# A change to a kernel

A Trainium2 kernel in raw Bass. Each change is traced through the code before it is run; then its result is given, and at the end why.

## The inputs

From the reference program:

~~~python
D_MODEL = 2048
BATCH = 1
SEQ = 256
DEPTH = 2
N_A_LAYERS = DEPTH // 2
N_B_LAYERS = DEPTH - N_A_LAYERS
HEAD_DIM = 128
N_HEADS = D_MODEL // HEAD_DIM
DILATED_GROUPS = ((128, 1), (512, 4), (2048, 16))
N_GROUPS = len(DILATED_GROUPS)
ATTN_BLOCK = 128
CONV_WIDTH = 31
D_FF = 4 * D_MODEL
PLE_DIM = 256
ROPE_THETA = 10000.0
LN_EPS = 1e-5
DEEPNORM_ALPHA = (2 * DEPTH) ** 0.25
DEEPNORM_BETA = (8 * DEPTH) ** -0.25
kernel_name = "yoco_conformer_dilated_hybrid"
_drawn_inputs = setup_inputs
def setup_inputs(seed: int = 0) -> dict:
    key = jax.random.key(seed)
    ks = jax.random.split(key, 24)
    f32 = jnp.float32
    D = D_MODEL
    def w(k, shape, fan_in, scale=1.0):
        return jax.random.normal(k, shape, f32) * (fan_in ** -0.5) * scale
    def gain(k, shape):
        return 1.0 + 0.02 * jax.random.normal(k, shape, f32)
    def bias(k, shape):
        return 0.02 * jax.random.normal(k, shape, f32)
    x = jax.random.normal(ks[0], (BATCH, SEQ, D), f32)
    p = jax.random.normal(ks[1], (DEPTH, BATCH, SEQ, PLE_DIM), f32)
    offsets = jax.random.randint(ks[2], (BATCH, 1), 0, 1024, dtype=jnp.int32)
    positions = (jnp.arange(SEQ, dtype=jnp.int32)[None, :] + offsets).astype(jnp.int32)
    w_k = w(ks[10], (D, D), D)
    w_v = w(ks[11], (D, D), D, DEEPNORM_BETA)
    w_kv = jnp.concatenate([w_k, w_v], axis=-1)
    return {
        "x": x,
        "p": p,
        "positions": positions,
        "conv_w_in": w(ks[3], (N_A_LAYERS, D, 2 * D), D),
        "conv_b_in": bias(ks[4], (N_A_LAYERS, 2 * D)),
        "conv_dw": w(ks[5], (N_A_LAYERS, CONV_WIDTH, 1, D), CONV_WIDTH),
        "conv_dw_b": bias(ks[6], (N_A_LAYERS, D)),
        "conv_ln_g": gain(ks[7], (N_A_LAYERS, D)),
        "conv_ln_b": bias(ks[8], (N_A_LAYERS, D)),
        "conv_w_out": w(ks[9], (N_A_LAYERS, D, D), D, DEEPNORM_BETA),
        "kv_ln_g": gain(ks[12], (D,)),
        "kv_ln_b": bias(ks[13], (D,)),
        "w_kv": w_kv,
        "attn_w_q": w(ks[14], (N_B_LAYERS, D, N_GROUPS * D), D),
        "attn_w_o": w(ks[15], (N_B_LAYERS, D, D), D, DEEPNORM_BETA),
        "ln1_g": gain(ks[16], (DEPTH, D)),
        "ln1_b": bias(ks[17], (DEPTH, D)),
        "mlp_up": w(ks[18], (DEPTH, D, D_FF), D),
        "mlp_down": w(ks[19], (DEPTH, D_FF, D), D_FF, DEEPNORM_BETA),
        "ln2_g": gain(ks[20], (DEPTH, D)),
        "ln2_b": bias(ks[21], (DEPTH, D)),
        "ple_proj": w(ks[22], (DEPTH, PLE_DIM, D), PLE_DIM),
        "ple_gate": w(ks[23], (DEPTH, D, D), D),
    }
def setup_inputs(seed=0):
    import zlib
    import numpy as np
    out = dict(_drawn_inputs(seed))
    spreads = {}
    factors = {'conv_b_in': 8.0,
     'conv_dw_b': 7.144,
     'conv_ln_g': 8.0,
     'conv_ln_b': 8.0,
     'kv_ln_g': 8.0,
     'kv_ln_b': 8.0}
    for name, (base, spread) in spreads.items():
        noise = np.random.default_rng([zlib.crc32(name.encode()), seed]).standard_normal(out[name].shape)
        drawn = base * np.exp(spread * noise) if base else spread * noise
        out[name] = __import__('jax').numpy.asarray(drawn.astype(out[name].dtype))
    for name, factor in factors.items():
        out[name] = (out[name] * factor).astype(out[name].dtype)
    return out
~~~

## The kernel

This version passes the check below. Parts that the changes do not touch are left out, as marked.

~~~python
from contextlib import ExitStack
import numpy as np
import concourse.bass as bass
from concourse import mybir
F32 = mybir.dt.float32
F32R = mybir.dt.float32r
BF16 = mybir.dt.bfloat16
I32 = mybir.dt.int32
ALU = mybir.AluOpType
ACT = mybir.ActivationFunctionType
P = 128
D = 2048
T = 256
TT = T // P
KT = D // P
F = 4 * D
COLS = 512
CHUNKS = D // COLS
PIECES = 8
KP = KT // PIECES
RAW = 4
TAPS = 31
PAD = TAPS - 1
HD = 128
HALF = HD // 2
HEADS = D // HD
HPU = COLS // HD
WINDOWS = ((128, 1), (512, 4), (2048, 16))
G = len(WINDOWS)
# ... lines 30 to 33 left out
SCALE = float(HD) ** -0.5
MASKED = -3.0e38
KEYS = (P, T)
PARAMS = TAPS + 3
UNITS = dict(conv=8, conv_out=4, mlp0=32, proj0=0, gate0=4, kv=8, q=12, attn_out=4, mlp1=32, proj1=0, gate1=4)
UNIT, QUARTER, GROUP, HIGH, ROWS = {}, {}, {}, {}, {}
_u = _q = 0
for _s, _n in UNITS.items():
    UNIT[_s], QUARTER[_s] = _u, _q
    _u += _n
    _q += 2 * _n if _n else 1
NORMS = ("conv_ln", "ln1_0", "ln2_0", "kv_ln", "ln1_1", "ln2_1")
ALL = TT * CHUNKS
_g = _h = _r = 0
for _s, _n in (("x", ALL), ("conv_ln", ALL), ("ln1_0", ALL), ("p0", TT), ("mlp0", 4 * ALL), ("ln2_0", ALL),
               ("gate0", ALL), ("kv_ln", ALL), ("k", ALL), ("o", ALL), ("ln1_1", ALL), ("p1", TT),
               ("mlp1", 4 * ALL), ("ln2_1", ALL)):
    GROUP[_s], HIGH[_s], ROWS[_s] = _g, _h, _r
    _g += _n
    _h += _n if _s != "k" else 0
    _r += _n if _s in NORMS else 0
def taken(u, t):
    return TT * u + t + 1
# ... lines 57 to 65 stand in the diff
class Count:
    def __init__(self, engine, sem):
        self.engine, self.sem, self.n, self.off = engine, sem, 0, 0
    def mark(self, instruction):
        instruction.then_inc(self.sem, 1)
        self.n += 1
        return self.n
    def wait(self, value):
        self.engine.wait_ge(self.sem, self.off + value)
    def link(self, instruction):
        self.wait(self.mark(instruction))
    def enter(self, i, by):
        self.off, self.by, self.at = i * by, by, self.n
    def leave(self, rounds):
        assert self.n - self.at == self.by, (self.n - self.at, self.by)
        self.off, self.n = 0, self.at + self.by * rounds
def trunk(nc, A, out):
    with ExitStack() as ctx:
# ... lines 84 to 93 left out
        SPLIT = KT * T * 4
# ... lines 95 to 98 left out
        a_hi = at("a_hi", [P, KT, T], F32R, r_a)
        a_lo = at("a_lo", [P, KT, T], F32R, r_a + SPLIT)
        o_tok = at("o_tok", [P, TT, D], F32, r_a)
        q_t = at("q_t", [P, G, HPU, T], F32, r_a + SPLIT)
        q_rot = at("q_rot", [P, TT, COLS], F32, r_a + SPLIT + G * HPU * T * 4)
        r_b = region(2 * SPLIT)
        b_hi = at("b_hi", [P, KT, T], F32R, r_b)
        b_lo = at("b_lo", [P, KT, T], F32R, r_b + SPLIT)
# ... lines 107 to 109 left out
        mask_f = at("mask_f", [P, G * sum(KEYS)], F32, r_b + SPLIT)
# ... lines 111 to 113 left out
        k_t = at("k_t", [P, HEADS, T], F32, r_g)
        r_v = region(TT * D * 4)
        v_tok = at("v_tok", [P, TT, D], F32, r_v)
# ... lines 117 to 124 left out
        r_s = region(2 * G * sum(KEYS) * 4)
        s_tok = at("s_tok", [P, TT, COLS], F32, r_s)
        p_hi = at("p_hi", [P, PLE // P, T], F32R, r_s + 4096)
        p_lo = at("p_lo", [P, PLE // P, T], F32R, r_s + 6144)
        silu = at("silu", [P, 2, 4, P], F32, r_s)
        u_pad = at("u_pad", [P, 2, PAD + T], F32, r_s)
        sig = at("sig", [P, 2, T], F32, r_s + 2304)
        c_copy = at("c_copy", [P, 2, T], F32, r_s + 4352)
        taps = at("taps", [P, 2, PARAMS], F32, r_s + 6400)
        soft = at("soft", [P, 2, G * sum(KEYS)], F32, r_s)
        mask = at("mask", [P, G * sum(KEYS)], BF16, region(G * sum(KEYS) * 2))
        ident = small("ident", [P, P])
        cos_t = small("cos_t", [P, TT, HALF])
        sin_t = small("sin_t", [P, TT, HALF])
        nsin_t = small("nsin_t", [P, TT, HALF])
        r_rot = region(COLS * 4)
        rot_tmp = at("rot_tmp", [P, COLS], F32, r_rot)
        p_tok = at("p_tok", [P, TT, PLE], F32, r_rot)
        stats = small("stats", [P, TT, 8, 6])
        mean_var = small("mean_var", [P, TT, 2])
        std = small("std", [P, TT])
        rstd = small("rstd", [P, TT])
        row_max = small("row_max", [P, 2, TT])
        neg_max = small("neg_max", [P, 2, TT])
        row_sum = small("row_sum", [P, 2, TT])
        row_inv = small("row_inv", [P, 2, TT])
        eps = small("eps", [P, 1])
        assert place["at"] <= nc.sbuf_top, (place["at"], nc.sbuf_top)
        bank = ctx.enter_context(nc.psum_tensor("bank", [P, 8, COLS], F32))
        def pair(n):
            return bank[:, 2 * (n % 2):2 * (n % 2) + 2, :]
        def group_out(g):
# ... lines 157 to 163 stand in the diff
        hi_done = sem("hi_done")
        lo_done = sem("lo_done")
        used = sem("used")
        first_done = sem("first_done")
        tile_free = sem("tile_free")
        x_landed = [sem(f"x_landed{i}") for i in range(CHUNKS)]
        const_landed = sem("const_landed")
        rows_landed = sem("rows_landed")
        p_landed = sem("p_landed")
        gain_landed = sem("gain_landed")
        params_turned = sem("params_turned")
        params_done = sem("params_done")
        angles_done = sem("angles_done")
        sines_done = sem("sines_done")
        mask_done = sem("mask_done")
        rows_ready = sem("rows_ready")
        group_done = sem("group_done")
        group_hi = sem("group_hi")
# ... lines 182 to 196 left out
        q_turned = sem("q_turned")
        q_copied = sem("q_copied")
        scores_done = sem("scores_done")
        soft_ready = sem("soft_ready")
        exp_done = sem("exp_done")
        prob_done = sem("prob_done")
        prob_turned = sem("prob_turned")
        prob_copied = sem("prob_copied")
        o_done = sem("o_done")
        o_stored = sem("o_stored")
# ... lines 207 to 226 left out
        def seen(t, g=0):
            return G * sum(KEYS[:t]) + g * KEYS[t]
        def prob_t(b):
            return soft[:, b, seen(1, 1):seen(1, 1) + sum(KEYS)]
        block = ctx.enter_context(nc.Block())
        @block.sync
        def _(sp):
            def piece(source, q, e, first=False):
                dst = raw[:, e % RAW, :, :]
                if source.shape[1] != KP:
                    dst = dst.rearrange("p k (h n) -> p (k h) n", h=2)
                if not first:
                    sp.wait_ge(lo_done, 4 * q + e - (RAW - 1))
                sp.dma_start(dst, source).then_inc(landed[e % RAW], 16)
# ... lines 241 to 257 left out
            def conv_piece(i, e, first=False):
                rows_ = slice(2 * KP * (e // 2), 2 * KP * (e // 2 + 1))
                piece(w_in[:, rows_, bass.ds(i * (COLS // 2) + e % 2 * D, COLS // 2)], 2 * i, e, first)
            for e in range(PIECES):
                conv_piece(0, e, first=e < RAW)
# ... lines 263 to 269 left out
            with sp.Fori(0, BLOCKS) as i:
                for g in range(G):
                    unit(w_q, QUARTER["q"] + 2 * g + 2 * G * i, g * D + i * COLS)
# ... lines 273 to 278 left out
        def _(pool):
            pool.dma_start(ident[:, :], A["consts"][:, 0:P]).then_inc(const_landed, 16)
# ... lines 281 to 287 left out
            def load_gains(k):
                for dst, row in zip((gain, shift), norm_rows[k]):
                    pool.dma_start(dst[:, :], row.partition_broadcast(P)).then_inc(gain_landed, 16)
# ... lines 291 to 301 left out
            for k in range(1, len(NORMS)):
                if k == NORMS.index("ln1_1"):
                    pool.wait_ge(soft_ready, HEADS)
# ... lines 305 to 309 left out
        def _(act):
            step = Count(act, act_step)
            def split_hi(q, e, turned, first=False):
                slot = (e + turned) % PIECES
                act.wait_ge(landed[e % RAW], 16 * (q + e // RAW) + 16)
                if not first:
                    act.wait_ge(used, 4 * q + e - (PIECES - 1))
                nc.scalar.activation(w_hi[:, slot, :, :], raw[:, e % RAW, :, :], ACT.Copy).then_inc(hi_done, 1)
# ... lines 318 to 320 left out
            def group_to_hi(g, t, dst, kt, off=0, blocks=4):
                act.wait_ge(group_done, off + g + 1)
                nc.scalar.activation(dst[:, kt:kt + blocks, tile(t)], group_out(g)[:, 0:blocks, :], ACT.Copy).then_inc(group_hi, 1)
# ... lines 324 to 326 left out
            def norm_to_hi(k, t):
                for c in range(CHUNKS):
                    g = GROUP[NORMS[k]] + CHUNKS * t + c
                    if k == 0:
# ... lines 331 to 334 left out
                        nc.scalar.activation(a_hi[:, 4 * c:4 * c + 4, tile(t)], silu[:, g % 2, :, :], ACT.Copy).then_inc(group_hi, 1)
                    else:
                        group_to_hi(g, t, a_hi, 4 * c)
                    if NORMS[k].startswith("ln1"):
                        nc.scalar.activation(x_tok[:, t, chunk(c)], x_tok[:, t, chunk(c)], ACT.Copy, scale=ALPHA).then_inc(scaled, 1)
# ... lines 340 to 352 left out
            for c in range(CHUNKS):
                for t in range(TT):
                    group_to_hi(GROUP["x"] + TT * c + t, t, a_hi, 4 * c)
                split_hi(0, 2 * c, 0, first=True)
                split_hi(0, 2 * c + 1, 0, first=True)
            act.wait_ge(const_landed, 64)
            nc.scalar.activation(mask[:, :], mask_f[:, :], ACT.Copy).then_inc(mask_done, 1)
# ... lines 360 to 362 left out
            def conv_store(j, half):
                act.wait_ge(conv_turned, j + 1)
                nc.scalar.activation(v_tok[:, :, bass.ds(j * T, T)], bank[:, 6 + half, :].rearrange("p (t n) -> p t n", t=TT),
                                     ACT.Copy).then_inc(conv_stored, 1)
            def conv_copy(j, half, first=False):
                act.wait_ge(conv_done, 2 * j + 2)
                if not first:
                    act.wait_ge(conv_turned, j)
                nc.scalar.activation(c_copy[:, :, :], bank[:, 4 + half, :].rearrange("p (k t) -> p k t", t=T),
                                     ACT.Copy).then_inc(conv_copied, 1)
            def conv_unit(j, q, half, first=False, store=True):
# ... lines 374 to 378 left out
                if not first:
                    act.wait_ge(tile_free, TT * j)
                for k in range(2):
                    nc.scalar.activation(sig[:, k, :], pair(half)[:, k, T:2 * T], ACT.Sigmoid,
# ... lines 383 to 385 left out
            conv_unit(0, 0, 0, first=True, store=False)
            conv_unit(1, 2, 1, store=False)
            conv_copy(0, 0, first=True)
# ... lines 389 to 392 left out
            last = UNITS["conv"] - 1
            conv_store(last - 1, 0)
            conv_copy(last, 1)
            conv_store(last, 1)
# ... lines 397 to 405 left out
            def sums_done(u, q, t):
                if t == 0:
                    act.wait_ge(first_done, u - UNIT["conv_out"] + 1)
                else:
                    act.wait_ge(used, 4 * q + 8)
            def project(layer):
                proj = f"proj{layer}"
                for c in range(CHUNKS):
                    act.wait_ge(used, 4 * QUARTER[proj] + c + 1)
                    nc.scalar.activation(v_tok[:, :, chunk(c)], pair(c), ACT.Copy).then_inc(proj_stored, 1)
                for e in range(4):
                    split_hi(QUARTER[proj] + 2, e, parity(proj))
            def mlp(layer):
                stage = f"mlp{layer}"
                def slab(s, first=False, last=False):
                    for c in range(2 * CHUNKS):
                        q, u = QUARTER[stage] + 2 * c + 16 * s, UNIT[stage] + c + 8 * s
# ... lines 423 to 425 left out
                        def rectify(t):
                            sums_done(u, q, t)
                            nc.scalar.activation(s_tok[:, t, :], pair(UNIT[stage] + c)[:, t, :], ACT.Relu).then_inc(relu_done, 1)
                        if c < CHUNKS:
                            rectify(0)
                        if last and c == 2 * CHUNKS - 1:
# ... lines 432 to 434 left out
                        if first and c == 0:
# ... lines 436 to 440 left out
                slab(0, first=True)
                with act.Fori(1, F // D - 1) as s:
                    slab(s)
                slab(F // D - 1, last=True)
            def ple(layer):
                gate = f"gate{layer}"
                for c in range(CHUNKS):
                    q, u = QUARTER[gate] + 2 * c, UNIT[gate] + c
# ... lines 449 to 451 left out
                    def gate_tile(t):
# ... lines 453 to 458 left out
                        nc.scalar.activation(s_tok[:, t, :], pair(u)[:, t, :], ACT.Sigmoid).then_inc(gate_done, 1)
                        act.wait_ge(x_new, n + 1)
                        if layer == 0:
                            nc.scalar.activation(x_tok[:, t, chunk(c)], s_tok[:, t, :], ACT.Copy).then_inc(x_kept, 1)
# ... lines 463 to 466 left out
                    if layer == 0 and c == CHUNKS - 1:
                        last_unit(NORMS.index("kv_ln"), q, parity(gate), evacuate=gate_tile, extra=lambda: to_b(c))
                        return
                    more = range(PIECES) if c < CHUNKS - 1 else ()
                    gate_tile(0)
                    splits(q, parity(gate), more[0:7])
                    gate_tile(1)
                    splits(q, parity(gate), more[7:8])
            add_units("conv_out", NORMS.index("ln1_0"))
            mlp(0)
            ple(0)
            plain_units("kv", UNITS["kv"])
            def exps(h):
                act.wait_ge(soft_ready, h + 1)
                for t in range(TT):
                    s = soft[:, h % 2, seen(t):seen(t, G)]
                    nc.scalar.activation(s, s, ACT.Exp, bias=neg_max[:, h % 2, t:t + 1],
# ... lines 484 to 494 stand in the diff
                    h = HPU * (i - 1)
                    if i and gap in SCORES:
                        exps(h + SCORES[gap])
                    if i and gap in TURN_P:
                        copy_probs(h + TURN_P[gap])
                    if i and gap in PV:
# ... lines 501 to 508 stand in the diff
                for c in range(CHUNKS):
                    group_to_hi(GROUP["o"] + CHUNKS * t + c, t, b_hi, 4 * c)
            add_units("attn_out", NORMS.index("ln1_1"))
            mlp(1)
            ple(1)
        @block.vector
        def _(dve):
            step = Count(dve, dve_step)
            link, mark = step.link, step.mark
            def split_lo(q, e, turned):
                slot = (e + turned) % PIECES
                dve.wait_ge(hi_done, 4 * q + e + 1)
                nc.vector.tensor_tensor(w_lo[:, slot, :, :], raw[:, e % RAW, :, :], w_hi[:, slot, :, :],
                                        ALU.subtract).then_inc(lo_done, 1)
            def splits(q, turned, pieces):
                for e in pieces:
                    split_lo(q + 2, e, turned)
# ... lines 526 to 531 left out
            def norm(k, t, parts, src, dst, with_lo=True):
# ... lines 533 to 537 left out
                def centre(c):
                    return mark(nc.vector.scalar_tensor_tensor(dst[:, t, chunk(c)], src[:, t, chunk(c)], mean_var[:, t, 0:1],
                                                               gain[:, chunk(c)], ALU.subtract, ALU.mult))
                centred = centre(0)
                for c in range(CHUNKS):
                    after = centre(c + 1) if c + 1 < CHUNKS else None
                    step.wait(centred)
                    nc.vector.scalar_tensor_tensor(dst[:, t, chunk(c)], dst[:, t, chunk(c)], rstd[:, t:t + 1],
# ... lines 546 to 553 left out
            def last_unit(k, q, turned, evacuate, src, dst, extra=lambda: None, beside=None):
                evacuate(0)
                norm(k, 0, CHUNKS, src, dst, with_lo=False)
# ... lines 557 to 562 left out
                norm(k, 1, CHUNKS, src, dst, with_lo=beside is None)
# ... lines 564 to 567 left out
            def sums_done(u, q, t):
                if t == 0:
                    dve.wait_ge(first_done, u - UNIT["conv_out"] + 1)
                else:
                    dve.wait_ge(used, 4 * q + 8)
            mark(nc.vector.memset(eps[:, :], EPS))
            mark(nc.vector.memset(u_pad[:, :, 0:PAD], 0.0))
# ... lines 575 to 578 left out
            link(nc.vector.tensor_copy(params[:, :, 0:TAPS], bank[:, 4, 0:KT * TAPS].rearrange("p (c w) -> p c w", w=TAPS)))
            for n, r in ((TAPS, 2), (TAPS + 1, 0), (TAPS + 2, 1)):
                last = nc.vector.tensor_copy(params[:, :, n], bank[:, 5, r * KT:(r + 1) * KT])
            last.then_inc(params_done, 1)
# ... lines 583 to 592 left out
            for dst, quarter in ((for_cos, 0.25), (for_sin, 0.0)):
                link(nc.vector.tensor_scalar(turns[:, :, :], angle[:, :, :], 1.0 / two_pi, quarter, ALU.mult, ALU.add))
                link(nc.vector.tensor_scalar(turns[:, :, :], turns[:, :, :], magic, magic, ALU.add, ALU.subtract))
                link(nc.vector.scalar_tensor_tensor(dst[:, :, :], turns[:, :, :], -part1, angle[:, :, :], ALU.mult, ALU.add))
                link(nc.vector.scalar_tensor_tensor(dst[:, :, :], turns[:, :, :], -part2, dst[:, :, :], ALU.mult, ALU.add))
                link(nc.vector.scalar_tensor_tensor(dst[:, :, :], turns[:, :, :], -part3, dst[:, :, :], ALU.mult, ALU.add))
                link(nc.vector.tensor_scalar(dst[:, :, :], dst[:, :, :], quarter * two_pi, pi, ALU.add, ALU.min))
                n = nc.vector.tensor_scalar(dst[:, :, :], dst[:, :, :], -pi, None, ALU.max)
# ... lines 601 to 605 left out
            def conv_stats(j):
                dve.wait_ge(conv_stored, j + 1)
                for t in range(TT):
                    mark(nc.vector.bn_stats(stats[:, t, bass.ds(j, 1), :], v_tok[:, t, bass.ds(j * T, T)]))
            def conv_unit(j, half, first=False, second=False):
                if not first:
                    dve.wait_ge(conv_done, 2 * j)
                link(nc.vector.tensor_copy(taps[:, :, :], params[:, bass.ds(2 * j, 2), :]))
                for k in range(2):
                    dve.wait_ge(sig_done, 2 * j + k + 1)
                    n = nc.vector.scalar_tensor_tensor(u_pad[:, k, PAD:PAD + T], pair(half)[:, k, 0:T],
                                                       taps[:, k, TAPS + 1:TAPS + 2], sig[:, k, :], ALU.add, ALU.mult)
                    n.then_inc(tile_free, 1)
                dve.wait_ge(tile_free, TT * j + 2)
                if not (first or second):
                    dve.wait_ge(conv_copied, j - 1)
                marks = [None, None]
                for w in range(TAPS):
                    for k in range(2):
                        acc = bank[:, 4 + half, k * T:(k + 1) * T]
                        u = u_pad[:, k, w:w + T]
# ... lines 627 to 631 left out
                        if w < TAPS - 1:
                            marks[k] = mark(n)
                        else:
                            n.then_inc(conv_done, 1)
            conv_unit(0, 0, first=True)
# ... lines 637 to 646 left out
            for t in range(TT):
                norm(0, t, UNITS["conv"], v_tok, v_tok)
            def add_units(stage, k):
                for c in range(CHUNKS):
                    u, q = UNIT[stage] + c, QUARTER[stage] + 2 * c
                    def add(t):
                        sums_done(u, q, t)
                        x = x_tok[:, t, chunk(c)]
                        nc.vector.scalar_tensor_tensor(x, x, ALPHA, pair(u)[:, t, :], ALU.mult, ALU.add).then_inc(tile_free, 1)
                        dve.wait_ge(tile_free, taken(u, t))
                        mark(nc.vector.bn_stats(stats[:, t, c, :], x))
# ... lines 658 to 668 left out
            def mlp(layer):
                stage = f"mlp{layer}"
                dve.wait_ge(scaled, ALL * (layer + 1))
                def slab(s, first=False, last=False):
                    for c in range(2 * CHUNKS):
                        q = QUARTER[stage] + 2 * c + 16 * s
                        u = UNIT[stage] + c + 8 * s
                        ps = pair(UNIT[stage] + c)
                        def up(t):
                            dve.wait_ge(relu_done, TT * (CHUNKS * (4 * layer + s) + c) + t + 1)
                            nc.vector.tensor_tensor(s_tok[:, t, :], s_tok[:, t, :], ps[:, t, :], ALU.mult).then_inc(tile_free, 1)
                        def down(t):
                            sums_done(u, q, t)
                            x = x_tok[:, t, chunk(c - CHUNKS)]
                            nc.vector.tensor_tensor(x, x, ps[:, t, :], ALU.add).then_inc(tile_free, 1)
                            if last:
                                dve.wait_ge(tile_free, taken(u, t))
                                mark(nc.vector.bn_stats(stats[:, t, c - CHUNKS, :], x))
# ... lines 687 to 689 left out
                        if last and c == 2 * CHUNKS - 1:
# ... lines 691 to 695 left out
                        if first and c == 0:
# ... lines 697 to 700 left out
                slab(0, first=True)
                with dve.Fori(1, F // D - 1) as s:
                    slab(s)
                slab(F // D - 1, last=True)
            def ple(layer):
                proj, gate = f"proj{layer}", f"gate{layer}"
                for c in range(CHUNKS):
                    q, u = QUARTER[gate] + 2 * c, UNIT[gate] + c
# ... lines 709 to 711 left out
                    def gate_tile(t):
                        dve.wait_ge(proj_stored, CHUNKS * layer + c + 1)
                        dve.wait_ge(gate_done, TT * (CHUNKS * layer + c) + t + 1)
                        nc.vector.tensor_tensor(s_tok[:, t, :], s_tok[:, t, :], v_tok[:, t, chunk(c)], ALU.mult).then_inc(tile_free, 1)
                        dve.wait_ge(tile_free, taken(u, t))
# ... lines 717 to 725 left out
                    if layer == 0 and c == CHUNKS - 1:
                        last_unit(NORMS.index("kv_ln"), q, parity(gate), gate_tile, x_tok, v_tok, extra=lambda: to_b(c))
# ... lines 728 to 733 left out
            def rotate(ps, dst, t):
                def halves(x):
                    return x.rearrange("p (h s f) -> p h s f", s=2, f=HALF)
                def table(x, n):
                    return x[:, t:t + 1, :].broadcast_to([P, n, HALF])
                mark(nc.vector.tensor_tensor(dst.rearrange("p (h f) -> p h f", f=HALF), ps.rearrange("p (h f) -> p h f", f=HALF),
                                             table(cos_t, 2 * HPU), ALU.mult))
                mark(nc.vector.tensor_tensor(halves(rot_tmp[:, :])[:, :, 0, :], halves(ps)[:, :, 1, :], table(nsin_t, HPU), ALU.mult))
                link(nc.vector.tensor_tensor(halves(rot_tmp[:, :])[:, :, 1, :], halves(ps)[:, :, 0, :], table(sin_t, HPU), ALU.mult))
                return nc.vector.tensor_tensor(dst, dst, rot_tmp[:, :], ALU.add)
            def keys_and_values():
                for c in range(2 * CHUNKS):
                    q, u = QUARTER["kv"] + 2 * c, UNIT["kv"] + c
                    if 1 <= c <= CHUNKS:
                        for t in range(TT):
                            n = TT * (c - 1) + t
                            dve.wait_ge(group_done, GROUP["k"] + n + 1)
                            nc.vector.tensor_copy(k_t[:, HPU * (c - 1):HPU * c, tile(t)], group_out(GROUP["k"] + n)).then_inc(group_free, 1)
                    def evacuate(t):
                        sums_done(u, q, t)
                        if c < CHUNKS:
                            rotate(pair(u)[:, t, :], s_tok[:, t, :], t).then_inc(tile_free, 1)
                            dve.wait_ge(tile_free, taken(u, t))
                        else:
                            nc.vector.tensor_copy(v_tok[:, t, chunk(c - CHUNKS)], pair(u)[:, t, :]).then_inc(tile_free, 1)
                    evacuate(0)
                    splits(q, parity("kv"), range(0, 7))
                    evacuate(1)
                    splits(q, parity("kv"), range(7, 8))
            dve.wait_ge(lo_done, 4 * QUARTER["conv_out"] + PIECES)
            add_units("conv_out", NORMS.index("ln1_0"))
            mlp(0)
            ple(0)
            keys_and_values()
            def masked_max(h):
# ... lines 769 to 777 stand in the diff
                nc.vector.tensor_scalar(neg_max[:, h % 2, :], row_max[:, h % 2, :], -1.0, None, ALU.mult).then_inc(soft_ready, 1)
            def add_groups(h):
                dve.wait_ge(exp_done, 2 * h + 2)
                mark(nc.vector.reciprocal(row_inv[:, h % 2, :], row_sum[:, h % 2, :]))
                part = [[soft[:, h % 2, seen(t, g):seen(t, g + 1)] for g in range(G)] for t in range(TT)]
                marks = [mark(nc.vector.tensor_tensor(part[t][0], part[t][0], part[t][1], ALU.add)) for t in range(TT)]
                for t in range(TT):
                    step.wait(marks[t])
                    n = nc.vector.tensor_tensor(part[t][0], part[t][0], part[t][2], ALU.add)
                n.then_inc(prob_done, 1)
            def copy_q(i, g, t):
# ... lines 789 to 821 stand in the diff
            add_units("attn_out", NORMS.index("ln1_1"))
            mlp(1)
            ple(1)
        @block.tensor
        def _(pe):
            def products(slot, hi, lo, kt, t, ps, first, last):
                for k in range(KP):
                    x_hi, x_lo = (x[:, kt + k, tile(t)] for x in (hi, lo))
                    for n, (x, w) in enumerate(((x_hi, w_hi), (x_hi, w_lo), (x_lo, w_hi))):
                        ins = nc.tensor.matmul(ps[:, t, :], x, w[:, slot, k, :], start=first and k == 0 and n == 0,
                                               stop=last and k == KP - 1 and n == 2)
                return ins
            def unit(q, u, turned, x, ps, ready=None, between=None, tiles_apart=True):
                order = [(t, e) for t in range(TT) for e in range(PIECES)]
                if not tiles_apart:
                    order.sort(key=lambda te: te[1])
                for t, e in order:
                    if between is not None:
                        between(t, e)
                    if e == 0:
                        pe.wait_ge(tile_free, taken(u - 2, t))
# ... lines 843 to 856 left out
            def turn_group(g, src, t, off=0, cols=0, blocks=4):
                if g >= 4:
                    pe.wait_ge(group_free, g - 3 + off)
                for k in range(blocks):
                    n = nc.tensor.transpose(group_out(g)[:, k, :], src[:, t, cols + k * P:cols + (k + 1) * P], ident[:, :])
                n.then_inc(group_done, 1)
            def turn_norm(name, t, c, src):
                n = CHUNKS * t + c
                pe.wait_ge(rows_ready, ROWS[name] + n + 1)
                turn_group(GROUP[name] + n, src, t, cols=c * COLS)
# ... lines 867 to 873 left out
            for c in range(CHUNKS):
                pe.wait_ge(x_landed[c], 16)
                for t in range(TT):
                    turn_group(GROUP["x"] + TT * c + t, x_tok, t, cols=c * COLS)
            def turn_params():
                pe.wait_ge(rows_landed, 48)
                pe.wait_ge(group_free, GROUP["x"] + ALL)
                for c in range(KT):
                    nc.tensor.transpose(bank[:, 4, c * TAPS:(c + 1) * TAPS], dw_rows[:, c * P:(c + 1) * P], ident[0:TAPS, 0:TAPS])
                nc.tensor.transpose(bank[:, 5, 0:3 * KT], bias_rows[:, :], ident[0:3 * KT, 0:3 * KT]).then_inc(params_turned, 1)
            def conv_turn(j, half):
                pe.wait_ge(conv_copied, j + 1)
                for t in range(TT):
                    for k in range(2):
                        n = nc.tensor.transpose(bank[:, 6 + half, t * T + k * P:t * T + (k + 1) * P], c_copy[:, k, t * P:(t + 1) * P], ident[:, :])
                n.then_inc(conv_turned, 1)
            def conv_unit(j, q, half, turn=None, first=False):
                if not first:
                    pe.wait_ge(tile_free, taken(j - 2, 1))
                for e in range(PIECES):
# ... lines 894 to 899 left out
                    for k in range(2 * KP):
                        kt = 2 * KP * (e // 2) + k
                        for b in range(2):
                            cols = slice(k % 2 * T + b * P, k % 2 * T + (b + 1) * P)
                            ws = [w[:, e, k // 2, cols] for w in (w_hi, w_lo)]
                            xs = [x[:, kt, :] for x in (a_hi, a_lo)]
                            for n, (w, x) in enumerate(((ws[0], xs[0]), (ws[1], xs[0]), (ws[0], xs[1]))):
                                ins = nc.tensor.matmul(pair(half)[:, b, side * T:(side + 1) * T], w, x,
# ... lines 908 to 910 left out
            conv_unit(0, 0, 0, turn=turn_params, first=True)
            conv_unit(1, 2, 1, first=True)
# ... lines 913 to 921 left out
            def add_units(stage, x, ready, between):
                def one(c, u, q, **more):
                    unit(q, u, parity(stage), x, pair(UNIT[stage] + c), **more)
                one(0, UNIT[stage], QUARTER[stage], ready=ready, between=between)
                one(1, UNIT[stage] + 1, QUARTER[stage] + 2)
                for c in range(2, CHUNKS):
                    one(c, UNIT[stage] + c, QUARTER[stage] + 2 * c)
            def mlp(layer):
# ... lines 930 to 937 left out
                def slab(s, first=False):
                    for c in range(2 * CHUNKS):
                        q, u = QUARTER[stage] + 2 * c + 16 * s, UNIT[stage] + c + 8 * s
                        def between(t, e):
                            if first and c == 0:
                                turn_p(t, e)
                            if (t, e) == (0, 2) and 1 <= c <= CHUNKS:
                                for n in range(TT):
                                    pe.wait_ge(tile_free, taken(u - 1, n))
                                    turn_group(GROUP[stage] + TT * (c - 1) + n, s_tok, n, off=ALL * s)
                        ready = None
                        if first and c == 0:
# ... lines 950 to 953 left out
                        unit(q, u, parity(stage), x, pair(UNIT[stage] + c), ready=ready, between=between)
                slab(0, first=True)
                with pe.Fori(1, F // D) as s:
                    slab(s)
            def ple(layer):
# ... lines 959 to 961 left out
                for c in range(CHUNKS):
                    if c < 2:
                        pe.wait_ge(tile_free, taken(UNIT[gate] - 2 + c, 1))
# ... lines 965 to 967 left out
                    for t in range(TT):
                        ins = products((c + parity(proj)) % PIECES, p_hi, p_lo, 0, t, pair(c), True, True)
                    ins.then_inc(used, 1)
                pe.wait_ge(proj_stored, CHUNKS * (layer + 1))
                for c in range(CHUNKS):
# ... lines 973 to 977 left out
                    unit(QUARTER[gate] + 2 * c, UNIT[gate] + c, parity(gate), (a_hi, a_lo), pair(UNIT[gate] + c),
# ... lines 979 to 982 left out
                for t in range(TT):
                    pe.wait_ge(x_new, TT * c + t + 1)
                    turn_group(GROUP["gate0"] + TT * c + t, s_tok, t)
            norm_first("conv_ln", v_tok)
            add_units("conv_out", (a_hi, a_lo), split_wait("conv_ln"), turn_second("conv_ln", v_tok, EAGER))
            mlp(0)
            ple(0)
            norm_first("kv_ln", v_tok)
            def kv_between(c):
                def between(t, e):
                    if c == 0:
                        turn_second("kv_ln", v_tok, SOON)(t, e)
                    if (t, e) == (0, 3) and 1 <= c <= CHUNKS:
                        for n in range(TT):
                            pe.wait_ge(tile_free, taken(UNIT["kv"] + c - 1, n))
                            turn_group(GROUP["k"] + TT * (c - 1) + n, s_tok, n)
                return between
            for c in range(2 * CHUNKS):
                unit(QUARTER["kv"] + 2 * c, UNIT["kv"] + c, parity("kv"), (a_hi, a_lo), pair(UNIT["kv"] + c),
                     ready=split_wait("kv_ln") if c == 0 else None, between=kv_between(c))
            def scores(h):
                hh = h % HPU
# ... lines 1005 to 1036 stand in the diff
                if turned[0]:
                    pe.wait_ge(q_copied, turned[0])
                if probs:
                    pe.wait_ge(prob_copied, probs)
                for hh in range(HPU):
                    n = nc.tensor.transpose(bank[:, TURN, hh * P:(hh + 1) * P], q_rot[:, t, hh * HD:(hh + 1) * HD], ident[:, :])
                n.then_inc(q_turned, 1)
                turned[0] += 1
            def q_between(i, g):
                def between(t, e):
                    if t:
                        return
                    gap, h = g * PIECES + e, HPU * (i - 1)
                    if gap in TURN_Q and (i or gap > 3):
                        probs = h + sum(x < gap for x in TURN_P) if i else 0
                        turn_q(i - (gap <= 3), *TURN_Q[gap], probs)
                    if i and gap in SCORES:
                        scores(h + SCORES[gap])
                    if i and gap in TURN_P:
                        turn_probs(h + TURN_P[gap], turned[0])
                    if i and gap in PV:
                        outputs(h + PV[gap])
                return between
            for i in range(BLOCKS):
                for g in range(G):
# ... lines 1062 to 1072 stand in the diff
            for t in range(TT):
                for c in range(CHUNKS):
                    turn_group(GROUP["o"] + CHUNKS * t + c, o_tok, t, cols=c * COLS)
            add_units("attn_out", (b_hi, b_lo), split_wait("o"), None)
            mlp(1)
            ple(1)
_INS = ("x", "p", "positions", "conv_w_in", "conv_b_in", "conv_dw", "conv_dw_b", "conv_ln_g", "conv_ln_b",
        "conv_w_out", "kv_ln_g", "kv_ln_b", "w_kv", "attn_w_q", "attn_w_o", "ln1_g", "ln1_b", "mlp_up",
        "mlp_down", "ln2_g", "ln2_b", "ple_proj", "ple_gate")
def shape_constants():
    freq = 10000.0 ** (-np.arange(HALF, dtype=np.float32) * np.float32(2.0 / HD))
    parts = [np.eye(P), np.broadcast_to(freq, (P, HALF))]
    for t, keys in enumerate(KEYS):
        back = (t * P + np.arange(P))[:, None] - np.arange(keys)[None, :]
        for window, dilation in WINDOWS:
            inside = (back >= 0) & (back <= window) & (back % dilation == 0)
            parts.append(np.where(inside, 0.0, MASKED))
    return np.ascontiguousarray(np.concatenate(parts, axis=1).astype(np.float32))
def kernel(**inputs):
# ... lines 1092 to 1099 left out
    out = nc.dram_tensor("out", (1, T, D), F32, kind="ExternalOutput").ap()
# ... lines 1101 to 1103 left out
~~~

## The check

Each version is built for the chip and then run in the instruction-level simulator with its race detector on. The run must end, and the outputs must be finite and agree with the reference within bounds. A version can fail by a data race, a semaphore race, a deadlock, NaN or inf, wrong values, a read of memory that it has not written, or a refusal by the build. The simulator fills memory that was never written with NaN and refuses most reads of bytes that still belong to an earlier tile.

## Change 1, to the kernel above

~~~diff
--- before.py
+++ after.py
@@ -57,9 +57,10 @@
 SCORES = {4 + 4 * n: n for n in range(HPU)}
 TURN_P = {6 + 4 * n: n for n in range(HPU)}
 PV = {7 + 4 * n: n for n in range(HPU)}
+ROTATE = {0: (2, 0), 1: (2, 1), 10: (0, 0), 14: (0, 1), 18: (1, 0), 20: (1, 1)}
 TURN_Q = {2: (2, 0), 3: (2, 1), 17: (0, 0), 19: (0, 1), 21: (1, 0), 23: (1, 1)}
-ROTATE = {0: 2, 8: 0, 20: 1}
 BLOCKS = HEADS // HPU
+LAST = HEADS - HPU
 EAGER = ((0, 0), (0, 0), (0, 2), (0, 4))
 SOON = ((1, 0), (1, 0), (1, 2), (1, 4))
 LATER = ((0, 6), (0, 7), (1, 0), (1, 1))
@@ -157,7 +158,24 @@
             return bank[:, 4 + g % 4, :].rearrange("p (k t) -> p k t", t=P)
         def tile(t):
             return slice(t * P, (t + 1) * P)
-        S1, S0, TURN = 4, 6, 7
+        def first_bank(h):
+            return 0 if h > LAST and h % 2 else 4
+        def head_bank(h, n):
+            return bank[:, first_bank(h) + n, :]
+        def scores_1(h, g):
+            return head_bank(h, g // 2)[:, g % 2 * T:(g % 2 + 1) * T]
+        def all_scores(h, t):
+            first = first_bank(h)
+            if t == 0:
+                return bank[:, first + 2, 0:G * P]
+            return bank[:, first:first + 2, :].rearrange("p b n -> p (b n)")[:, 0:G * T]
+        def scores_0(h, g):
+            return head_bank(h, 2)[:, g * P:(g + 1) * P]
+        def output(h, t):
+            return head_bank(h, 1)[:, T + t * HD:T + (t + 1) * HD]
+        def turned_probs(h):
+            return head_bank(h, 3)
+        TURN = 7
         def sem(name):
             return ctx.enter_context(nc.semaphore(name))
         landed = [sem(f"landed{i}") for i in range(RAW)]
@@ -484,11 +502,11 @@
                                          accum_out=row_sum[:, h % 2, t:t + 1]).then_inc(exp_done, 1)
             def copy_probs(h):
                 act.wait_ge(prob_turned, h + 1)
-                nc.scalar.activation(prob_t(h % 2), bank[:, TURN, 0:sum(KEYS)], ACT.Copy).then_inc(prob_copied, 1)
+                nc.scalar.activation(prob_t(h % 2), turned_probs(h)[:, 0:sum(KEYS)], ACT.Copy).then_inc(prob_copied, 1)
             def store_o(h):
                 act.wait_ge(o_done, h + 1)
                 for t in range(TT):
-                    nc.scalar.activation(o_tok[:, t, h * HD:(h + 1) * HD], bank[:, S0, t * HD:(t + 1) * HD], ACT.Copy,
+                    nc.scalar.activation(o_tok[:, t, h * HD:(h + 1) * HD], output(h, t), ACT.Copy,
                                          scale=row_inv[:, h % 2, t:t + 1]).then_inc(o_stored, 1)
             for i in range(BLOCKS):
                 for gap in range(G * PIECES):
@@ -501,8 +519,10 @@
                         store_o(h + PV[gap])
                     q = QUARTER["q"] + 2 * (G * i + gap // PIECES)
                     split_hi(q + 2, gap % PIECES, parity("q"))
-            for h in range(HEADS - HPU, HEADS):
-                exps(h)
+            exps(LAST)
+            for h in range(LAST, HEADS):
+                if h + 1 < HEADS:
+                    exps(h + 1)
                 copy_probs(h)
                 store_o(h)
             for t in range(TT):
@@ -769,9 +789,8 @@
                 dve.wait_ge(scores_done, h + 1)
                 if h >= 2:
                     dve.wait_ge(o_done, h - 1)
-                for t, b in ((0, S0), (1, S1)):
-                    scores = bank[:, b:b + 2, :].rearrange("p b n -> p (b n)")[:, 0:G * KEYS[t]]
-                    mark(nc.vector.tensor_tensor_reduce(out=soft[:, h % 2, seen(t):seen(t, G)], in0=scores,
+                for t in range(TT):
+                    mark(nc.vector.tensor_tensor_reduce(out=soft[:, h % 2, seen(t):seen(t, G)], in0=all_scores(h, t),
                                                         in1=mask[:, seen(t):seen(t, G)], scale=SCALE, scalar=MASKED,
                                                         op0=ALU.add, op1=ALU.max, accum_out=row_max[:, h % 2, t:t + 1]))
                 step.wait(step.n)
@@ -789,33 +808,35 @@
                 dve.wait_ge(q_turned, TT * (G * i + g) + t + 1)
                 nc.vector.tensor_copy(q_t[:, g, :, t * P:(t + 1) * P],
                                       bank[:, TURN, :].rearrange("p (h t) -> p h t", t=P)).then_inc(q_copied, 1)
-            def rotate_q(i, g):
+            def rotate_q(i, g, t):
                 u = G * i + g
                 dve.wait_ge(used, 4 * (QUARTER["q"] + 2 * u) + 8)
                 if u:
-                    dve.wait_ge(q_turned, TT * u)
-                for t in range(TT):
-                    rotate(pair(UNIT["q"] + u)[:, t, :], q_rot[:, t, :], t).then_inc(tile_free, 1)
-                    dve.wait_ge(tile_free, taken(UNIT["q"] + u, t))
+                    dve.wait_ge(q_turned, TT * (u - 1) + t + 1)
+                rotate(pair(UNIT["q"] + u)[:, t, :], q_rot[:, t, :], t).then_inc(tile_free, 1)
+                dve.wait_ge(tile_free, taken(UNIT["q"] + u, t))
             for i in range(BLOCKS):
                 for gap in range(G * PIECES):
                     h = HPU * (i - 1)
-                    if gap in ROTATE and (i or gap):
-                        rotate_q(i - (gap == 0), ROTATE[gap])
                     if gap in TURN_Q and (i or gap > 3):
                         copy_q(i - (gap <= 3), *TURN_Q[gap])
+                    if gap in ROTATE and (i or gap > 3):
+                        rotate_q(i - (gap <= 3), *ROTATE[gap])
                     if i and gap in SCORES:
                         masked_max(h + SCORES[gap])
-                    if i and gap - 1 in SCORES:
-                        add_groups(h + SCORES[gap - 1])
+                        add_groups(h + SCORES[gap])
                     q = QUARTER["q"] + 2 * (G * i + gap // PIECES)
                     split_lo(q + 2, gap % PIECES, parity("q"))
-            rotate_q(BLOCKS - 1, G - 1)
-            copy_q(BLOCKS - 1, G - 1, 0)
-            copy_q(BLOCKS - 1, G - 1, 1)
-            for h in range(HEADS - HPU, HEADS):
-                masked_max(h)
+            for t in range(TT):
+                rotate_q(BLOCKS - 1, G - 1, t)
+            for t in range(TT):
+                copy_q(BLOCKS - 1, G - 1, t)
+            masked_max(LAST)
+            masked_max(LAST + 1)
+            for h in range(LAST, HEADS):
                 add_groups(h)
+                if h + 2 < HEADS:
+                    masked_max(h + 2)
             for t in range(TT):
                 for c in range(CHUNKS):
                     group_to_lo("o", CHUNKS * t + c, t, b_hi, b_lo, 4 * c)
@@ -1005,32 +1026,32 @@
                 if h % HPU == 0:
                     pe.wait_ge(q_copied, TT * G * (h // HPU + 1))
                 if h:
-                    pe.wait_ge(soft_ready, h)
-                    pe.wait_ge(o_stored, TT * h)
+                    pe.wait_ge(soft_ready, h if h <= LAST else h - 1)
                 for g in range(G):
-                    nc.tensor.matmul(bank[:, S0, g * P:(g + 1) * P], q_t[:, g, hh, 0:P], k_t[:, h, 0:P], start=True, stop=True)
+                    nc.tensor.matmul(scores_0(h, g), q_t[:, g, hh, 0:P], k_t[:, h, 0:P], start=True, stop=True)
                 for g in range(G):
-                    n = nc.tensor.matmul(bank[:, S1 + g // 2, (g % 2) * T:(g % 2 + 1) * T], q_t[:, g, hh, P:T], k_t[:, h, :],
-                                         start=True, stop=True)
+                    n = nc.tensor.matmul(scores_1(h, g), q_t[:, g, hh, P:T], k_t[:, h, :], start=True, stop=True)
                 n.then_inc(scores_done, 1)
             def turn_probs(h, copied):
                 pe.wait_ge(prob_done, h + 1)
                 if copied:
                     pe.wait_ge(q_copied, copied)
                 if h:
-                    pe.wait_ge(prob_copied, h)
+                    pe.wait_ge(prob_copied, h if h <= LAST else h - 1)
+                dst = turned_probs(h)
                 part = [soft[:, h % 2, seen(t):seen(t, 1)] for t in range(TT)]
-                nc.tensor.transpose(bank[:, TURN, 0:P], part[0], ident[:, :])
-                nc.tensor.transpose(bank[:, TURN, P:2 * P], part[1][:, 0:P], ident[:, :])
-                nc.tensor.transpose(bank[:, TURN, 2 * P:3 * P], part[1][:, P:T], ident[:, :]).then_inc(prob_turned, 1)
+                nc.tensor.transpose(dst[:, 0:P], part[0], ident[:, :])
+                nc.tensor.transpose(dst[:, P:2 * P], part[1][:, 0:P], ident[:, :])
+                nc.tensor.transpose(dst[:, 2 * P:3 * P], part[1][:, P:T], ident[:, :]).then_inc(prob_turned, 1)
             def outputs(h):
                 pe.wait_ge(prob_copied, h + 1)
+                if h:
+                    pe.wait_ge(o_stored, TT * (h if h <= LAST else h - 1))
                 p_t = prob_t(h % 2)
                 cols = slice(h * HD, (h + 1) * HD)
-                nc.tensor.matmul(bank[:, S0, 0:HD], p_t[:, 0:P], v_tok[:, 0, cols], start=True, stop=True)
-                nc.tensor.matmul(bank[:, S0, HD:2 * HD], p_t[:, P:2 * P], v_tok[:, 0, cols], start=True, stop=False)
-                nc.tensor.matmul(bank[:, S0, HD:2 * HD], p_t[:, 2 * P:3 * P], v_tok[:, 1, cols], start=False, stop=True) \
-                  .then_inc(o_done, 1)
+                nc.tensor.matmul(output(h, 0), p_t[:, 0:P], v_tok[:, 0, cols], start=True, stop=True)
+                nc.tensor.matmul(output(h, 1), p_t[:, P:2 * P], v_tok[:, 0, cols], start=True, stop=False)
+                nc.tensor.matmul(output(h, 1), p_t[:, 2 * P:3 * P], v_tok[:, 1, cols], start=False, stop=True).then_inc(o_done, 1)
             turned = [0]
             def turn_q(i, g, t, probs):
                 pe.wait_ge(tile_free, taken(UNIT["q"] + G * i + g, t))
@@ -1062,11 +1083,12 @@
                     u = G * i + g
                     unit(QUARTER["q"] + 2 * u, UNIT["q"] + u, parity("q"), (b_hi, b_lo), pair(UNIT["q"] + u),
                          between=q_between(i, g), tiles_apart=False)
-            last = HEADS - HPU
-            turn_q(BLOCKS - 1, G - 1, 0, last)
-            turn_q(BLOCKS - 1, G - 1, 1, last)
-            for h in range(last, HEADS):
-                scores(h)
+            turn_q(BLOCKS - 1, G - 1, 0, LAST)
+            turn_q(BLOCKS - 1, G - 1, 1, LAST)
+            scores(LAST)
+            for h in range(LAST, HEADS):
+                if h + 1 < HEADS:
+                    scores(h + 1)
                 turn_probs(h, turned[0])
                 outputs(h)
             pe.wait_ge(o_stored, TT * HEADS)
~~~

### Trace

1. Hunks in order.
- H1: ROTATE becomes per (group, tile) at gaps 0, 1, 10, 14, 18, 20; LAST = 12.
- H2: bank helpers. `first_bank` is 0 for heads 13 and 15, else 4. Tile-1 scores use first and first+1, tile-0 scores first+2, probabilities first+3. `output` moves from bank 6 to first+1, columns 256..511.
- H3: `copy_probs` and `store_o` read through the helpers.
- H4: the ScalarE tail runs `exps(h + 1)` ahead.
- H5: `masked_max` reads `all_scores`.
- H6: `rotate_q` per tile, new `q_turned` value; `copy_q` before it; `add_groups` in the gap of `masked_max`; VectorE tail reordered.
- H7: `scores` loses its `o_stored` wait, `outputs` gains one; tail waits relaxed by one head.
- H8: the PE tail runs `scores(h + 1)` ahead.

2. Shapes. `scores_1(h, 2)` is bank first+1, columns 0..255. `all_scores(h, 1)` covers 768 columns: bank first, then columns 0..255 of first+1. `output(h, t)` is columns 256..383 and 384..511 of first+1. The bytes are disjoint from the scores and within bounds. The bank, however, is shared, over all 128 partitions.

3. Removed wait: `pe.wait_ge(o_stored, TT * h)` in `scores`. Before, it ordered `store_o(h - 1)` ahead of every score matmul of head h. Now `scores(h)` writes bank 5 and `store_o(h - 1)` reads bank 5 on ScalarE. Does anything else order the two in the main loop?

4. Block i = 1, heads 0 and 1. PE runs `outputs(0)` at gap 7 and raises o_done to 1; `scores(1)` comes at gap 8. ScalarE at gap 7 runs `store_o(0)`, then `split_hi(q + 2, 7, ...)`; the piece split at a gap belongs to the next unit. The waits in `scores(1)` are `soft_ready >= 1` only, raised by VectorE at gap 4, before `outputs(0)`. `between(0, 0)` is called at gap 8 before that unit's piece waits. The last piece wait PE has passed is for piece 7 of unit 3, split during unit 2, in block 0. The `tile_free` wait at e == 0 comes from VectorE rotations at gaps 0 and 1. None of these follows `store_o(0)`.

5. The piece waits of `unit` (lines 843 to 856) are left out. By the printed splits, a piece used at gap g was split at gap g - 8. Even piece 0 of unit 4 was split at gap 0, long before ScalarE's gap 7.

6. So after o_done reaches 1, ScalarE reads bank 5 columns 256..511. Meanwhile PE finishes the products of piece 7 and issues `scores_1(1, 2)` into bank 5 columns 0..255, unordered. The Trainium skill, page "PSUM — Partial Sum Buffer", states that two engines on one bank and quadrant collide even at disjoint columns. It says guards must go by bank, not by address. This is a bank conflict between a TensorE write and a ScalarE read. A second unordered pair follows: `masked_max(1)` waits only `scores_done >= 2` and reads bank 5 on VectorE while `store_o(0)` may still be reading it; that page counts read against read as well. The pattern repeats at gaps 12 and 16 and in blocks 2 and 3. For head 4, at gap 4 of the next block, PE has passed piece waits split at gaps 20 and later, which follow `store_o(3)` at gap 19 on ScalarE.

7. `outputs(h)` against readers of bank 5. `masked_max(h)` precedes it through exp_done, prob_done, prob_turned and prob_copied. `store_o(h - 1)` is closed by the new `o_stored >= TT * h`. The accumulation group of `output(h, 1)` has its two matmuls adjacent, so no `start=True` falls between them.

8. Rotation timing. Unit u = 3i + g occupies gaps 8g..8g+7. `rotate_q` of (0,0) at gap 10 and (0,1) at gap 14 come after unit g = 0 ends at gap 7. (1,0) at 18 and (1,1) at 20 come after gap 15. (2,t) at gaps 0 and 1 belongs to the previous block. PE unit g = 2 needs `taken(u - 2, t)` at gap 16, given at gaps 10 and 14. Unit g = 0 of the next block needs gaps 18 and 20. Unit g = 1 needs gaps 0 and 1. All are earlier gaps, and VectorE's order of `tile_free` increments stays ascending in (u, t).

9. `q_rot` reuse. `rotate_q(u, t)` waits `q_turned >= 2(u - 1) + t + 1`, the turn of (u - 1, t). The values by gap:
- Gap 10, u = 3: needs 5, from the turn (2,0) at gap 2.
- Gap 18, u = 4: needs 7, from the turn at gap 17.
- Gap 20: needs 8, from gap 19.
- Gap 0, u = 5: needs 11 - 2 = 9, from gap 21.
- Gap 1: needs 10, from gap 23.
The turns wait on rotations at earlier gaps: 17 on 10, 19 on 14, 21 on 18, 23 on 20, 2 on 0, 3 on 1. No cycle forms, and the overwrite of `q_rot[:, t]` follows its transpose.

10. `add_groups(h)` in gap 4 + 4n waits `exp_done >= 2h + 2`. ScalarE runs `exps(h)` at the same gap after `soft_ready`, with its earlier splits needing only `used` from earlier units and DMA slots freed by earlier `lo_done`. This resolves. `row_inv[:, h % 2]` is rewritten by `add_groups(h + 2)`, which waits for `exps(h + 2)`, issued on ScalarE behind `store_o(h)`.

11. Tail progress. PE runs scores 12, 13, turn 12, out 12, then scores 14 (soft_ready 13), turn 13, out 13 (o_stored 24), and scores 15 (soft_ready 14). VectorE runs max 12, max 13, add 12, max 14 (o_done 13), add 13, max 15 (o_done 14). ScalarE runs exps 12, 13, copy 12, store 12, exps 14, copy 13. `exps(14)` needs max 14, which needs scores 14 and out 12; PE issues both before turn 13, and add 13 comes after max 14. The chain completes without deadlock.

12. Tail banks. `scores(13)` writes banks 0..2, part of the projection pairs. It follows `scores(12)`, which waits `q_copied >= 24`, after every rotation, so those reads are done. `scores(14)` writes bank 5 after waiting only `soft_ready >= 13`, while `store_o(12)` reads bank 5 with no order. `scores(15)` and `store_o(13)` meet the same way in bank 1. `turn_probs(14)` waits `prob_copied >= 13`, which covers copy 12 in bank 7.

13. Weighing. No operand is illegal, no byte is read unwritten, no wait cycle was found, and values are unaffected at byte level. The first fault is the unordered TensorE write and ScalarE read of bank 5 at block 1, `scores(1)` against `store_o(0)`. The missing order holds on every schedule and recurs in the tail. The forecast is a PSUM bank conflict reported as a data race. A pass would require the check to track disjoint columns of one bank separately.

Verdict before the run: it fails with a data race (chance of passing: 22 in 100).

### Result

The version failed with a data race.

~~~text
PsumBankConflict: PSUM bank conflict (core 0): PE WRITE(bank) and the earlier Activation READ(bank) both use PSUM bank 5, partitions 0-31, and nothing orders them: the earlier instruction is Activation instruction #693 and engine PE is only synchronized with Activation instructions through #690.
Prior Instruction I-3767 : ACT Activation out=[dt.float32@o_tok_54_set+2048:[[4096, 128], [1, 128]]] in=[dt.float32@bank_set+2944:[[4096, 128], [1, 128]], 0, dt.float32@row_inv_98_set+1:[[4, 128], [1, 1]], 0] func=ActivationFunctionType.Copy  update:S[o_stored]++1
Current Instruction I-15015 :  PE Matmult out=[dt.float32@bank_set+2560:[[4096, 128], [1, 256]]] in=[dt.float32@k_t_65_set+256:[[4096, 128], [1, 256]], dt.float32@q_t_55_set+2432:[[3072, 128], [1, 128]]] start_tensor_calc=True stop_tensor_calc=True tile_size=(128, 128) tile_position=(0, 0)  update:S[scores_done]++1
~~~

## Trying a fix

Step 6 found this fault: PE instruction I-15015 is `scores_1(1, 2)` and Activation I-3767 is the second tile of `store_o(0)`, both in bank 5. A repair must order each store before the next scores in its bank; `scores` serves, since `masked_max` then follows through `scores_done`.

~~~diff
--- before.py
+++ after.py
@@ -1028,4 +1028,5 @@
                 if h:
                     pe.wait_ge(soft_ready, h if h <= LAST else h - 1)
+                    pe.wait_ge(o_stored, TT * (h if h <= LAST else h - 1))
                 for g in range(G):
                     nc.tensor.matmul(scores_0(h, g), q_t[:, g, hh, 0:P], k_t[:, h, 0:P], start=True, stop=True)
~~~

Through head 12 the wait covers the preceding head's store. Head 14 waits for 26 and head 15 for 28, covering stores 12 and 13 in banks 5 and 1. Those outputs are already issued, so the tail still runs scores one head ahead. The risk is a circular wait or another hidden bank conflict; ScalarE needs only earlier PE pieces for each store, and the other bank reuses appear ordered, so a pass is likely. Chance of passing: 88 in 100.

The patched version passed the check.

The pass confirms that the one added wait is enough for this check; the patched version was not run on a chip. The patch cures the fault. It gives up the overlap of a head's scores with the preceding head's stores in the main loop, and leaves the same wait in `outputs` redundant, a line that could go. "ScalarE needs only earlier PE pieces for each store" is false: `store_o` also waits for `o_done`, raised by `outputs`.

## Why change 1 failed

The rule is that two engines must be ordered per bank and quadrant, even at disjoint columns; the Trainium skill page "PSUM — Partial Sum Buffer" states it. In the passing kernel `pe.wait_ge(o_stored, TT * h)` in `scores` gave that order. A chip would be harmed whenever the accesses overlap in time: by that page, status 1004 and mostly wrong data for the colliding read (not run).

The trace in hindsight. The forecast was right. Steps 3, 4 and 6 decided it; the result settles step 13's doubt, as disjoint columns are not tracked apart.

Step 6 holds one false count: "piece waits split at gaps 20 and later". `scores(4)` is issued before piece 4's wait, so PE has passed pieces 0 to 3, split at gaps 16 to 19. Of these, only the gap 19 split follows `store_o(3)`. Step 6 is also wrong about its second pair: VectorE's `split_lo` at gap 7 waits on `hi_done` for the `split_hi` that ScalarE issues behind `store_o(0)`, so `masked_max(1)` at gap 8 already follows both stores.

Step 10 is wrong that the earlier splits need `used` only from earlier units. `split_hi(q + 2, e, ...)` waits for `used` to reach `4 * q + e + 1`, which is piece e of the current unit. Those pieces lie at earlier gaps than the `exps(h)` in question, so the step's conclusion stands.

Steps 4 to 6 rested on left-out piece waits. The patched version lacks the tail faults of step 12 by reading: heads 14 and 15 wait for `o_stored` 26 and 28, covering `store_o(12)` and `store_o(13)`.

To carry over. When PSUM regions are repacked and a wait is moved to the instruction that rewrites the same bytes, list every access by another engine to the same bank and quadrant. Each needs an order, even at disjoint columns.
